# A change to a kernel

A Trainium2 kernel in raw Bass. Each change is traced through the code before it is run; then its result is given, and at the end why.

## The inputs

From the reference program:

~~~python
D_MODEL = 1024
BATCH = 1
SEQ = 128
DEPTH = 2
DEC_BATCH = 1
DEC_SEQ = 256
PAST_LEN = 128
GRID_W = 64
N_MIXERS = 2
N_LAYERS_A = (DEPTH + 1) // 2
N_LAYERS_B = DEPTH // 2
HD_A = 64
H_A = D_MODEL // (2 * HD_A)
H_B = 16
HD_B = D_MODEL // H_B
NA_KH = 8
NA_KW = 16
ROPE_BASE = 10000.0
N_GROUPS = 4
EXP_PER_GROUP = 8
N_EXPERTS = N_GROUPS * EXP_PER_GROUP
TOP_K = 2
D_EXPERT = 512
MOE_BLOCK = 128
Q_BLOCK = 128
LN_EPS = 1e-5
DEEPNORM_ALPHA = (2.0 * DEPTH) ** 0.25
DEEPNORM_BETA = (8.0 * DEPTH) ** -0.25
kernel_name = 'hybrid_diffattn_natten_hmoe_prefix_step'
_drawn_inputs = setup_inputs
def setup_inputs(seed: int = 0) -> dict:
    key = jax.random.key(seed)
    ks = jax.random.split(key, 26)
    f32 = jnp.float32
    D = D_MODEL
    def nrm(k, shape, scale):
        return jax.random.normal(k, shape, f32) * scale
    return {
        'x_prompt': nrm(ks[0], (BATCH, SEQ, D), 1.0),
        'x_sample': nrm(ks[1], (DEC_BATCH, DEC_SEQ, D), 1.0),
        'cache_a_k': nrm(ks[2], (DEC_BATCH, N_LAYERS_A, PAST_LEN, 2 * H_A, HD_A), 1.0),
        'cache_a_v': nrm(ks[3], (DEC_BATCH, N_LAYERS_A, PAST_LEN, H_A, 2 * HD_A), 1.0),
        'cache_b_k': nrm(ks[4], (DEC_BATCH, N_LAYERS_B, PAST_LEN, H_B, HD_B), 1.0),
        'cache_b_v': nrm(ks[5], (DEC_BATCH, N_LAYERS_B, PAST_LEN, H_B, HD_B), 1.0),
        'c': nrm(ks[6], (DEC_BATCH, D), 1.0),
        'c_ctx': nrm(ks[7], (D,), 1.0),
        'w_ada': nrm(ks[8], (DEPTH, D, 6 * D), 0.5 * D ** -0.5),
        'b_ada': nrm(ks[9], (DEPTH, 6 * D), 0.02),
        'ln_g': 1.0 + nrm(ks[10], (DEPTH, 2, D), 0.02),
        'ln_b': nrm(ks[11], (DEPTH, 2, D), 0.02),
        'w_qkv_a': nrm(ks[12], (N_LAYERS_A, D, 3 * D), D ** -0.5),
        'lam_a': nrm(ks[13], (N_LAYERS_A, 4, HD_A), 0.1),
        'subln_a': 1.0 + nrm(ks[14], (N_LAYERS_A, 2 * HD_A), 0.02),
        'w_o_a': nrm(ks[15], (N_LAYERS_A, D, D), DEEPNORM_BETA * D ** -0.5),
        'w_qkv_b': nrm(ks[16], (N_LAYERS_B, D, 3 * D), D ** -0.5),
        'rpb_b': nrm(ks[17], (N_LAYERS_B, H_B, 2 * NA_KH - 1, 2 * NA_KW - 1), 0.02),
        'w_o_b': nrm(ks[18], (N_LAYERS_B, D, D), DEEPNORM_BETA * D ** -0.5),
        'w_rg': nrm(ks[19], (DEPTH, D, N_GROUPS), D ** -0.5),
        'b_rg': nrm(ks[20], (DEPTH, N_GROUPS), 0.01),
        'w_re': nrm(ks[21], (DEPTH, D, N_EXPERTS), D ** -0.5),
        'b_re': nrm(ks[22], (DEPTH, N_EXPERTS), 0.01),
        'w_gate': nrm(ks[23], (DEPTH, N_EXPERTS, D, D_EXPERT), D ** -0.5),
        'w_up': nrm(ks[24], (DEPTH, N_EXPERTS, D, D_EXPERT), D ** -0.5),
        'w_down': nrm(ks[25], (DEPTH, N_EXPERTS, D_EXPERT, D), DEEPNORM_BETA * D_EXPERT ** -0.5),
    }
def setup_inputs(seed=0):
    import zlib
    import numpy as np
    out = dict(_drawn_inputs(seed))
    spreads = {}
    factors = {'cache_b_k': 6.238,
     'cache_b_v': 5.197,
     'lam_a': 8.0,
     'subln_a': 31.501,
     'rpb_b': 200.0,
     'b_rg': 54.463,
     'b_re': 64.0}
    for name, (base, spread) in spreads.items():
        noise = np.random.default_rng([zlib.crc32(name.encode()), seed]).standard_normal(out[name].shape)
        drawn = base * np.exp(spread * noise) if base else spread * noise
        out[name] = jnp.asarray(drawn.astype(out[name].dtype))
    for name, factor in factors.items():
        out[name] = (out[name] * factor).astype(out[name].dtype)
    return out
~~~

## The kernel

This version passes the check below. Parts that the changes do not touch are left out, as marked.

~~~python
from contextlib import ExitStack
import math
import numpy as np
import concourse.bass as bass
from concourse import mybir
P = 128
D = 1024
KD = D // P
NT = 3
LAYERS = 2
HEADS = 16
HD = 64
PAIRS = HEADS // 2
NE = 32
NG = 4
# ... lines 16 to 22 stand in the diff
GU, DN = 4, 2
POOL_CHUNKS = (3, 5)
CH = 2048
GRID_W = 64
NA_KH, NA_KW = 8, 16
ROWS = 256 // GRID_W
BM = 6
# ... lines 30 to 36 left out
F32R = mybir.dt.float32r
I32 = mybir.dt.int32
# ... lines 39 to 55 stand in the diff
    c[:, C_IOTA:C_IOTA + P] = p[None, :]
    c[:, C_TOK:C_TOK + NT] = p[:, None] + P * np.arange(NT)[None, :]
# ... lines 58 to 62 left out
    for i in range(2):
        c[:, C_ROPE + i * 64:C_ROPE + i * 64 + 32] = np.cos(ang[i])
        c[:, C_ROPE + i * 64 + 32:C_ROPE + i * 64 + 64] = np.sin(ang[i])
# ... lines 66 to 72 stand in the diff
                    w_rg, b_rg, w_re, b_re, w_gate, w_up, w_down, consts,
                    y_prompt, y_sample, new_a_k, new_a_v, new_b_k, new_b_v):
    ctx = ExitStack()
    with ctx:
        def sb(name, shape, dt=F32):
            return ctx.enter_context(nc.sbuf_tensor(name, shape, dt))
        def overlay(tensors):
            with ExitStack() as s:
                return [s.enter_context(nc.sbuf_tensor(n, shape, dt)) for n, shape, dt in tensors]
        def sem(name):
# ... lines 83 to 89 stand in the diff
        wr = sb("wr", [P, LAYERS, KD, NG + NE])
# ... lines 91 to 103 left out
        rstd = sb("rstd", [P, 8])
# ... lines 105 to 112 stand in the diff
        mrow, badb = overlay([("mrow", [2, 6 * D], F32), ("badb", [2, 6 * D], F32)])
# ... lines 114 to 128 stand in the diff
        prob = [hTf[:, 768 * (1 + i):768 * (2 + i)].rearrange("p (h n) -> p h n", h=2) for i in range(2)]
# ... lines 130 to 132 left out
        rt = kT[:, :, :].rearrange("p k n -> p (k n)")
        ypair = qkv[:, :, :].rearrange("p t n -> p (t n)").rearrange("p (s d) -> p s d", d=D)
        hank = o[:, :, :].rearrange("p t n -> p (t n)")
        ps_t = ctx.enter_context(nc.psum_tensor("ps", [P, 8 * 512], F32))
        ps = ps_t[:, :].rearrange("p (b n) -> p b n", b=8)
# ... lines 138 to 145 stand in the diff
        xmod = nc.dram_tensor("xmod", (NT * P, D), F32).ap()
        ybuf = nc.dram_tensor("ybuf", (TOPK * NT * P + BLK, D), F32).ap()
        bpad = nc.dram_tensor("bpad", (2, HEADS * BM, P), F32).ap()
        ld_small = sem("ld_small")
        ld_bada = sem("ld_bada")
        st_land = [sem(f"st_land{i}") for i in range(RING)]
# ... lines 152 to 156 left out
        mblk_saved = [sem(f"mblk_saved{i}") for i in range(3)]
# ... lines 158 to 164 left out
        h_rdy, hT_ps, hT_rdy = sem2("h_rdy"), sem2("hT_ps"), sem2("hT_rdy")
        qkv_done, qkv_ev = sem2("qkv_done"), sem2("qkv_ev")
        roped = sem("roped")
        qk_ps, qT_ev, kT_ev = sem2("qk_ps"), sem2("qT_ev"), sem2("kT_ev")
        sc_done, negm_rdy, exp_done, comb_done = sem2("sc_done"), sem2("negm_rdy"), sem2("exp_done"), sem2("comb_done")
        pT_done, pT_ev, pv_done, o_ev, o_rdy = sem2("pT_done"), sem2("pT_ev"), sem2("pv_done"), sem2("o_ev"), sem2("o_rdy")
        oT_ps, oT_rdy = sem2("oT_ps"), sem2("oT_rdy")
        xm_rdy, xmod_w, xT_ps, xT_rdy = sem2("xm_rdy"), sem2("xmod_w"), sem2("xT_ps"), sem2("xT_rdy")
# ... lines 173 to 184 stand in the diff
        QKV0 = [ADA, 2 * ADA + 18]
# ... lines 186 to 195 left out
        def wait_chunk(eng, n):
            eng.wait_ge(st_land[n % RING], 16 * (n // RING + 1))
        def table(eng, col, lo, hi):
            return eng.value_load(tabi[0:1, bass.ds(col, 1)] if not isinstance(col, int) else tabi[0:1, col:col + 1],
                                  min_val=lo, max_val=hi)
# ... lines 201 to 228 stand in the diff
                    sp.wait_ge(st_free, m * RING + s + 1)
# ... lines 230 to 233 left out
            def load_bias(b):
                if b:
                    sp.wait_ge(st_free, ada_end(b - 1))
                sp.dma_start(mbias[:, :], b_ada[1:2, b * 512:(b + 1) * 512]).then_inc(mbias_ld, 16)
            def load_ada(half):
                for i in range(6):
                    b = 6 * half + i
                    for c in range(2):
# ... lines 242 to 248 stand in the diff
                            raw[:, s, :].rearrange("p (k n) -> p k n", k=4),
# ... lines 250 to 255 left out
            for l in range(LAYERS):
# ... lines 257 to 265 left out
                for cidx, nk in enumerate(WO_K):
                    n = WO0[l] + cidx
                    sp.wait_ge(st_free, n + 1)
                    sp.dma_start(raw[:, n % RING, 0:nk * D].rearrange("p (k n) -> p k n", k=nk),
                                 wo[:, k:k + nk, :]).then_inc(st_land[n % RING], 16)
                    k += nk
                if l == 0:
# ... lines 273 to 291 stand in the diff
                    load(i - 1, range(GU, RING))
                    load(i, range(2, GU))
                load(n_act - 1, range(GU, RING))
                if l == 0:
                    load_ada(1)
        @block.gpsimd
        def _(pool):
            for hf in range(2):
                pool.dma_start(bpad[hf], consts[0:HEADS * BM, C_ZERO:C_ZERO + P]).then_inc(pad_zero, 16)
            pool.wait_ge(pad_zero, 32)
            for hf in range(2):
                pool.dma_start(bpad[hf].rearrange("(h m) n -> h m n", m=BM)[:, :, 48:48 + 2 * NA_KW - 1],
                               rpb_b[0, :, 5 - hf:5 - hf + BM, :]).then_inc(pad_done, 16)
# ... lines 305 to 319 left out
            for l in range(LAYERS):
# ... lines 321 to 323 left out
                if l == 1:
                    for r in range(2):
                        if r:
                            pool.wait_ge(flip_done, 6)
                        for hf in range(2):
                            src = bass.AP(tensor=bpad.tensor, offset=(hf * HEADS * BM + r * 8 * BM) * P,
# ... lines 330 to 341 left out
                if l == 1:
                    for i in range(3):
                        pool.wait_ge(mblk_saved[i], 64)
# ... lines 345 to 347 left out
                pool.wait_ge(xm_rdy[l], NT)
# ... lines 349 to 355 stand in the diff
                    pool.tensor_copy(idx[:, :], toki[:, bass.ds(b, 1)] if not isinstance(b, int) else toki[:, b:b + 1])\
# ... lines 357 to 361 left out
                def store(b):
# ... lines 363 to 401 stand in the diff
                pool.dma_start(ypair[:, 0:2 * NT, :], ybuf[0:2 * NT * P, :].rearrange("(s p) d -> p s d", p=P))\
# ... lines 403 to 405 left out
            for t in range(NT):
                pool.wait_ge(x_rdy[1], t + 1)
                dst = y_prompt[0] if t == 0 else y_sample[0, (t - 1) * P:t * P, :]
# ... lines 409 to 411 left out
        def _(act):
            small = 0
            def load(dst, src):
                nonlocal small
                act.dma_start(dst, src).then_inc(ld_small, 16)
# ... lines 417 to 423 stand in the diff
            load(x[:, 0, :], x_prompt[0])
# ... lines 425 to 446 left out
            for l in range(LAYERS):
# ... lines 448 to 497 left out
                rx = rt[:, 64:64 + 15]
# ... lines 499 to 561 stand in the diff
                if l == 0:
                    for b in range(6, 12):
                        take_ada(b)
        @block.tensor
# ... lines 566 to 571 stand in the diff
                    pe.wait_ge(st_land[s], (m + 1) * 16)
                    if s % 2 == 0:
                        pe.wait_ge(ada_evac, m * 3 + s // 2 + 1)
                    for kk in range(4):
                        k = 4 * (s % 2) + kk
                        ins = mm(ps[0:2, s // 2, :], cond[:, k, :], raw[:, s, kk * 512:(kk + 1) * 512],
                                 start=(k == 0), stop=(k == KD - 1))
                    ins.then_inc(st_free, 1)
            def ada_block(b):
# ... lines 581 to 583 left out
                for c in range(2):
                    n = ADA1[b // 6] + 2 * (b % 6) + c
                    wait_chunk(pe, n)
                    for kk in range(4):
                        k = 4 * c + kk
                        ins = mm(out, cond[:, k, :], raw[:, n % RING, kk * 512:(kk + 1) * 512],
# ... lines 590 to 594 left out
            def transpose_tiles(src, ready, done):
                for t in range(NT):
                    pe.wait_ge(ready, t + 1)
                    for k in range(KD):
                        ins = nc.tensor.transpose(tile_ps(t)[:, k * P:(k + 1) * P],
# ... lines 600 to 612 left out
            for l in range(LAYERS):
# ... lines 614 to 710 left out
                for t in range(NT):
                    for k in range(KD):
                        ins = mm(ps[:, 6, t * w36:(t + 1) * w36], hT[:, k, t * P:(t + 1) * P], wr[:, l, k, :],
# ... lines 714 to 723 left out
                for t in range(NT):
                    ins = mm(ps[0:NE, 5, 0:1], a_all[:, t, :], ones[:, 0:1], start=(t == 0), stop=(t == NT - 1))
                ins.then_inc(rt_pe[l], 1)
                pe.wait_ge(rt_dve[l], 3)
                mm(ps[0:NE, 4, 0:2], tri[0:NE, 0:NE], rt[0:NE, 600:602], start=True, stop=True)
# ... lines 729 to 799 stand in the diff
                transpose_x(0)
# ... lines 801 to 807 stand in the diff
                        ada_block(b)
                    pe.wait_ge(mblk_ev, 12)
        @block.vector
        def _(dve):
            v = nc.vector
            def chain(ins):
                dve.drain()
                return ins
# ... lines 816 to 824 stand in the diff
                    dve.wait_ge(st_free, m * RING + RING + 2 * i + 2)
                    at = bass.ds(m * 1536 + i * 512, 512)
                    v.tensor_tensor(mrow[:, at], ps[0:2, i, :], badb[:, at], ALU.add).then_inc(ada_evac, 1)
            dve.wait_ge(ld_small, 16 * (3 + 2 + 4 * LAYERS + 2))
            lv = lamb[:, :].rearrange("p (a b d) -> p a b d", a=2, b=2)
            chain(v.tensor_tensor(lv[:, :, 0, :], lv[:, :, 0, :], lv[:, :, 1, :], ALU.mult))
            v.tensor_reduce(lam[:, 0:2], lv[:, :, 0, :], AX, ALU.add).then_inc(lam_rdy, 1)
# ... lines 832 to 887 left out
            for l in range(LAYERS):
# ... lines 889 to 1007 left out
                def col(a, n):
                    return rt[:, a:a + n]
# ... lines 1010 to 1043 left out
                v.tensor_tensor(rx[:, :, NG], col(6, NT), col(3, NT), ALU.subtract).then_inc(rt_dve[l], 1)
                v.tensor_tensor(a_all, e1, e2, ALU.add).then_inc(rt_dve[l], 1)
# ... lines 1046 to 1054 stand in the diff
                dve.wait_ge(rt_pe[l], 3)
                first_b, ordn, last_b = rt[0:NE, 604:605], rt[0:NE, 605:606], rt[0:NE, 606:607]
                chain(v.tensor_copy(rt[0:NE, 604:606], ps[0:NE, 4, 0:2]))
# ... lines 1058 to 1066 stand in the diff
                sp_ = col(928, 96).rearrange("p (t e) -> p t e", t=NT)
# ... lines 1068 to 1070 left out
                for k, one in enumerate((e1, e2)):
                    chain(v.tensor_tensor(one, one, sp_, ALU.mult))
# ... lines 1073 to 1079 stand in the diff
                rowf = col(2032, 2 * NT)
                for k in range(TOPK):
                    v.tensor_scalar(rowf.rearrange("p (t k) -> p t k", k=TOPK)[:, :, k], cst[:, C_TOK:C_TOK + NT],
# ... lines 1083 to 1090 stand in the diff
                dve.wait_ge(rt_pe[l], 4)
# ... lines 1092 to 1107 stand in the diff
                chain(v.tensor_tensor(col(9, NT), col(9, NT), col(12, NT), ALU.mult))
# ... lines 1109 to 1162 stand in the diff
                for t in range(NT):
# ... lines 1164 to 1191 left out
~~~

## The check

Each version is built for the chip and then run in the instruction-level simulator with its race detector on. The run must end, and the outputs must be finite and agree with the reference within bounds. A version can fail by a data race, a semaphore race, a deadlock, NaN or inf, wrong values, a read of memory that it has not written, or a refusal by the build. The simulator fills memory that was never written with NaN and refuses most reads of bytes that still belong to an earlier tile.

## Change 1, to the kernel above

~~~diff
--- before.py
+++ after.py
@@ -16,7 +16,11 @@
 EPG = NE // NG
 DE = 512
 TOPK = 2
-BLK = 64
+G = 4
+BLK = P // G
+W = 2 * DE // G
+WD = D // G
+MT = W // P
 NB = (NT * P * TOPK + NE * (BLK - 1)) // BLK
 NBX = NB + 2
 RING = 6
@@ -39,17 +43,18 @@
 ACT = mybir.ActivationFunctionType
 ALU = mybir.AluOpType
 AX = mybir.AxisListType.X
-C_ID, C_II, C_FLIP, C_TRI, C_ONE, C_IOTA, C_TOK, C_ROPE, C_WIN, C_ZERO, C_THR = np.cumsum(
-    [0, P, BLK, P, P, P, P, NT, 2 * 2 * 32, GRID_W, P]).tolist()
-C_N = C_THR + 8
-T_LIST, T_ORD, T_FIRST, T_NACT, T_NBLK = 0, 32, 32 + 48, 32 + 96, 32 + 97
+NTHR = NT * P // BLK
+C_ID, C_POS, C_FLIP, C_TRI, C_ONE, C_IOTA, C_TOK, C_ROPE, C_WIN, C_THR, C_SPARE, C_PIECE, C_ZERO = np.cumsum(
+    [0, P, P, P, P, P, P, NT, 2 * 2 * 32, GRID_W, NTHR, 1, 1]).tolist()
+C_N = C_ZERO + P
+T_LIST, T_START, T_ORD, T_NACT, T_NBLK = 0, 32, 64, 64 + 64, 64 + 65
 T_LAST = T_NBLK + 1
 T_N = T_LAST + 1
 def constants():
     c = np.zeros((P, C_N), np.float32)
     p = np.arange(P)
     c[p, C_ID + p] = 1.0
-    c[p, C_II + p % BLK] = 1.0
+    c[:, C_POS:C_POS + P] = p[None, :] % BLK
     c[p, C_FLIP + (p // 64) * 64 + 63 - p % 64] = 1.0
     c[:, C_TRI:C_TRI + P] = p[:, None] < p[None, :]
     c[:, C_ONE:C_ONE + P] = 1.0
@@ -66,7 +71,9 @@
     q, k = p[:, None] % 64, np.arange(GRID_W)[None, :]
     start = np.clip(q - NA_KW // 2, 0, GRID_W - NA_KW)
     c[:, C_WIN:C_WIN + GRID_W] = np.where((k >= start) & (k < start + NA_KW), 0.0, -BIG)
-    c[:, C_THR:C_THR + 6] = BLK * np.arange(6)[None, :]
+    c[:, C_THR:C_THR + NTHR] = BLK * np.arange(NTHR)[None, :]
+    c[:, C_SPARE] = TOPK * NT * P + 1 + p % BLK
+    c[:, C_PIECE] = p // BLK
     return c
 def backbone_kernel(nc, x_prompt, x_sample, cache_a_k, cache_a_v, cache_b_k, cache_b_v, c, c_ctx,
                     w_ada, b_ada, ln_g, ln_b, w_qkv_a, lam_a, subln_a, w_o_a, w_qkv_b, rpb_b, w_o_b,
@@ -83,7 +90,7 @@
             return ctx.enter_context(nc.semaphore(name))
         def sem2(name):
             return [sem(f"{name}_{l}") for l in range(LAYERS)]
-        cst = sb("cst", [P, C_N])
+        cst = sb("cst", [P, C_ZERO])
         x = sb("x", [P, NT, D])
         raw = sb("raw", [P, RING, CH])
         modb = sb("modb", [P, 4, D])
@@ -105,8 +112,8 @@
         mbias = sb("mbias", [1, 512])
         gatew = sb("gatew", [P, 2, NT])
         sloti = sb("sloti", [P, 2 * NT], I32)
-        rowi = sb("rowi", [BLK, NBX], I32)
-        idy = sb("idy", [BLK, 1], I32)
+        rowi = sb("rowi", [P, NBX], I32)
+        idy = sb("idy", [P, 1], I32)
         toki = sb("toki", [BLK, NBX], I32)
         idx = sb("idx", [BLK, 1], I32)
         tabi = sb("tabi", [1, T_N], I32)
@@ -114,15 +121,13 @@
         qkv, hT, qT, kT, kctx, vctx, o = overlay([
             ("qkv", [P, NT, 3 * D], F32), ("hT", [P, KD, NT * P], F32), ("qT", [P, KD, NT * P], F32),
             ("kT", [P, KD, 4 * P], F32), ("kctx", [P, D], F32), ("vctx", [P, D], F32), ("o", [P, NT, D], F32)])
-        wh, wl = overlay([("wh", [P, RING, CH], F32R), ("wl", [P, RING, CH], F32R)])
         sb("large_region", [P, 2 * RING * CH])
         rope, t1 = overlay([("rope", [P, 4, 512], F32), ("t1", [P, D], F32)])
-        (mst,) = overlay([("mst", [2, 3, 512], F32)])
         (btab,) = overlay([("btab", [P, HEADS * BM * GRID_W], F32)])
-        xs, hs, xg, gsb, usb, sg, hm, yl, yo = overlay([
-            ("xs", [P, KD, 2 * BLK], F32R), ("hs", [P, 4, 2 * BLK], F32R), ("xg", [BLK, D], F32),
-            ("gsb", [P, DE], F32), ("usb", [P, DE], F32), ("sg", [P, 4 * BLK], F32), ("hm", [P, 4 * BLK], F32),
-            ("yl", [BLK, D], F32), ("yo", [BLK, D], F32)])
+        yo, xs, xg, gu, sg, hm, _, mst = overlay([
+            ("yo", [P, WD], F32), ("xs", [P, KD, BLK], F32), ("xg", [BLK, D], F32), ("gu", [P, W], F32),
+            ("sg", [P, MT, 64], F32), ("hm", [P, MT, 64], F32),
+            ("small_gap", [P, 3072 - (WD + KD * BLK + D + W + 2 * MT * 64)], F32), ("mst", [2, 3, 512], F32)])
         sb("small_region", [P, 6144])
         hTf = hT[:, :, :].rearrange("p k n -> p (k n)")
         s_sb = hTf[:, 0:768].rearrange("p (h n) -> p h n", h=2)
@@ -138,8 +143,7 @@
         def tile_ps(t):
             return ps_t[:, 1024 * t:1024 * (t + 1)]
         ident = cst[:, C_ID:C_ID + P]
-        ident64 = cst[0:BLK, C_ID:C_ID + BLK]
-        stack2 = cst[:, C_II:C_II + BLK]
+        ident_blk = cst[0:BLK, C_ID:C_ID + BLK]
         ones = cst[:, C_ONE:C_ONE + P]
         tri = cst[:, C_TRI:C_TRI + P]
         mdram = nc.dram_tensor("mdram", (LAYERS, 2, 6 * D), F32).ap()
@@ -173,12 +177,10 @@
         rt_pe, rt_dve, rt_act = sem2("rt_pe"), sem2("rt_dve"), sem2("rt_act")
         tab_rdy, tok_rdy = sem2("tab_rdy"), sem2("tok_rdy")
         moe_land = [[sem(f"moe_land{l}_{i}") for i in range(RING)] for l in range(LAYERS)]
-        gu_high, gu_used, dn_high, dn_used = sem2("gu_high"), sem2("gu_used"), sem2("dn_high"), sem2("dn_used")
-        gu_rest, up_rest, dn_rest, dn2_rest = sem2("gu_rest"), sem2("up_rest"), sem2("dn_rest"), sem2("dn2_rest")
+        gu_used, dn_used = sem2("gu_used"), sem2("dn_used")
         idx_rdy, idy_rdy, gath, xg_used = sem2("idx_rdy"), sem2("idy_rdy"), sem2("gath"), sem2("xg_used")
-        xsh_rdy, xsl_rdy = sem2("xsh_rdy"), sem2("xsl_rdy")
-        g_rdy, u_rdy, gut_done, sg_rdy, hm_rdy = sem2("g_rdy"), sem2("u_rdy"), sem2("gut_done"), sem2("sg_rdy"), sem2("hm_rdy")
-        hh_rdy, hl_rdy, yo_rdy, y_wr = sem2("hh_rdy"), sem2("hl_rdy"), sem2("yo_rdy"), sem2("y_wr")
+        xs_rdy, gu_ev, ht_done, sg_rdy, hm_rdy = sem2("xs_rdy"), sem2("gu_ev"), sem2("ht_done"), sem2("sg_rdy"), sem2("hm_rdy")
+        yo_rdy, y_wr = sem2("yo_rdy"), sem2("y_wr")
         pool_steps, pe_steps = sem("pool_steps"), sem("pe_steps")
         yg_ld, x_rdy = sem2("yg_ld"), sem2("x_rdy")
         ADA = 24
@@ -201,28 +203,13 @@
         def wait_apart(eng, step, s, value):
             eng.wait_ge(s, value)
             eng.sem_inc(step, 1)
-        def high(l, s, e):
-            return (gu_high[l], e * GU + s + 1) if s < GU else (dn_high[l], e * DN + (s - GU + 1))
-        def rest(l, s, e):
-            if s < 3:
-                return gu_rest[l], e * 3 + (s + 4)
-            return (up_rest, dn_rest, dn2_rest)[s - 3][l], e + 2
-        def chunk_use(l, s, b):
-            return (gu_used[l], b * GU + (s + 1 - GU)) if s < GU else (dn_used[l], b * DN + (s + 1 - GU - DN))
-        def rests(eng, unit, l, b, ordn, chunks):
-            for s in chunks:
-                eng.wait_ge(*high(l, s, ordn))
-                if not (isinstance(b, int) and b == 0):
-                    eng.wait_ge(*chunk_use(l, s, b))
-                unit.tensor_tensor(wl[:, s, :], raw[:, s, :], wh[:, s, :].bitcast(F32), ALU.subtract)\
-                    .then_inc((gu_rest, gu_rest, gu_rest, up_rest, dn_rest, dn2_rest)[s][l], 1)
+        def taken(l, s, start):
+            return (gu_used[l], start * 2 + (s // 2 + 1)) if s < GU else (dn_used[l], start * 2 + (s - GU + 1))
+        def read_up(b):
+            return b * 2 + 4
         block = ctx.enter_context(nc.Block())
         @block.sync
         def _(sp):
-            def taken(l, s, i):
-                if s < 3:
-                    return gu_rest[l], i * 3 + (s + 1)
-                return (up_rest, dn_rest, dn2_rest)[s - 3][l], i + 1
             with sp.Fori(0, 4) as m:
                 for s in range(RING):
                     col = m * 1536 + (s // 2) * 512
@@ -242,7 +229,7 @@
                         n = ADA1[half] + 2 * i + c
                         s = n % RING
                         if half and i < 3:
-                            sp.wait_ge(*taken(0, s, n_act))
+                            sp.wait_ge(*taken(0, s, n_blk))
                         else:
                             sp.wait_ge(st_free, n + 1)
                         sp.dma_start(
@@ -273,19 +260,27 @@
                     load_ada(0)
                 sp.wait_ge(tab_rdy[l], 1)
                 n_act = table(sp, T_NACT, 2, NE)
+                n_blk = table(sp, T_NBLK, 24, NB)
                 def load(i, chunks):
                     e = table(sp, T_LIST + i, 0, NE - 1)
+                    start = table(sp, T_START + i, 0, NB)
                     for s in chunks:
                         if s >= GU or isinstance(i, int):
                             sp.wait_ge(st_free, MOE0[l] + s + 1)
                         if not isinstance(i, int):
-                            sp.wait_ge(*taken(l, s, i))
-                        w = (w_gate, w_up, w_down)[s // 2]
-                        src = w[l, bass.ds(e, 1)]
-                        kk = KD if s < GU else 4
-                        part = kk // 2
-                        src = src.rearrange("a (p k) n -> p (a k) n", k=kk)[:, part * (s % 2):part * (s % 2 + 1), :]
-                        sp.dma_start(raw[:, s, :].rearrange("p (k n) -> p k n", k=part), src).then_inc(moe_land[l][s], 16)
+                            sp.wait_ge(*taken(l, s, start))
+                        if s < GU:
+                            src = (w_gate, w_up)[s % 2][l, bass.ds(e, 1)]
+                            src = src.rearrange("a (p k) n -> p (a k) n", k=KD)[:, 4 * (s // 2):4 * (s // 2) + 4, :]
+                            dst = raw[:, s, :].rearrange("p (k n) -> p k n", k=4)
+                        else:
+                            src = w_down[l, bass.ds(e, 1)]
+                            if G == 4:
+                                src = src.rearrange("a (g p m) n -> p (a g) m n", g=2, m=2)[:, s - GU, :, :]
+                            else:
+                                src = src.rearrange("a (p m) n -> p (a m) n", m=4)[:, 2 * (s - GU):2 * (s - GU) + 2, :]
+                            dst = raw[:, s, :].rearrange("p (m n) -> p m n", m=2)
+                        sp.dma_start(dst, src).then_inc(moe_land[l][s], 16)
                 load(0, range(GU))
                 with sp.Fori(1, n_act) as i:
                     load(i, range(2))
@@ -349,7 +344,7 @@
                 pool.dma_start(xmod.rearrange("(t p) d -> p t d", p=P), qkv[:, :, 0:D]).then_inc(xmod_w[l], 16)
                 pool.wait_ge(tok_rdy[l], 1)
                 pool.wait_ge(tab_rdy[l], 1)
-                n_blk = table(pool, T_NBLK, 12, NB)
+                n_blk = table(pool, T_NBLK, 24, NB)
                 pool.wait_ge(xmod_w[l], 16)
                 pool.wait_ge(out_done, 32 * (l + 1))
                 def gather(b):
@@ -363,39 +358,25 @@
                     wait_apart(pool, pool_steps, yo_rdy[l], b + 2)
                     pool.tensor_copy(idy[:, :], rowi[:, bass.ds(b, 1)]).then_inc(idy_rdy[l], 1)
                     wait_apart(pool, pool_steps, idy_rdy[l], b + 1)
-                    pool.indirect_dma_start(out=ybuf, out_offset=bass.IndirectOffsetOnAxis(ap=idy[:, 0:1], axis=0),
+                    pool.indirect_dma_start(out=ybuf.rearrange("r (j w) -> (r j) w", j=G),
+                                            out_offset=bass.IndirectOffsetOnAxis(ap=idy[:, 0:1], axis=0),
                                             in_=yo[:, :], in_offset=None).then_inc(y_wr[l], 16)
                 def next_gather(b):
                     pool.wait_ge(xg_used[l], b + 1)
                     pool.wait_ge(gath[l], (b + 1) * 16)
                     gather(b + 1)
-                def split_ahead(b):
-                    ord_next = table(pool, T_ORD + 1 + b, 0, NE - 1)
-                    first_next = table(pool, T_FIRST + 1 + b, 0, 1)
-                    with pool.If(first_next > 0):
-                        rests(pool, nc.gpsimd, l, b + 1, ord_next, [3])
-                def split_own(b):
-                    ordn = table(pool, T_ORD + b, 0, NE - 1)
-                    first = table(pool, T_FIRST + b, 0, 1)
-                    with pool.If(first > 0):
-                        rests(pool, nc.gpsimd, l, b, ordn, [5])
                 gather(0)
-                rests(pool, nc.gpsimd, l, 0, 0, [3])
                 next_gather(0)
-                rests(pool, nc.gpsimd, l, 0, 0, [5])
                 next_gather(1)
                 if l == 0:
                     pool.wait_ge(mod_used, 2)
                     for i in range(3):
                         pool.wait_ge(mblk_saved[i], 32)
                     load_mod(1, 0)
-                split_ahead(0)
                 with pool.Fori(1, n_blk) as b:
-                    split_own(b)
                     next_gather(b + 1)
                     store(b - 1)
-                    split_ahead(b)
-                store(table(pool, T_LAST, 11, NB - 1))
+                store(table(pool, T_LAST, 23, NB - 1))
                 wait_apart(pool, pool_steps, gath[l], n_blk * 16 + 32)
                 wait_apart(pool, pool_steps, y_wr[l], n_blk * 16)
                 load_ln(l, 1)
@@ -417,7 +398,7 @@
                 small += 16
             load(condr[:, 0, :], c_ctx.rearrange("(p k) -> p k", k=KD))
             load(condr[:, 1, :], c[0].rearrange("(p k) -> p k", k=KD))
-            load(cst[:, :], consts)
+            load(cst[:, :], consts[:, 0:C_ZERO])
             act.wait_ge(ld_small, small)
             act.activation(cond[:, :, :].rearrange("p k c -> p c k"), condr[:, :, :], ACT.Silu).then_inc(cond_rdy, 1)
             act.dma_start(badb[:, :], b_ada[0:1, :].to_broadcast([2, 6 * D])).then_inc(ld_bada, 16)
@@ -499,63 +480,20 @@
                 act.wait_ge(rt_dve[l], 1)
                 act.activation(rx, rx, ACT.Exp).then_inc(rt_act[l], 1)
                 act.wait_ge(tab_rdy[l], 1)
-                n_blk = table(act, T_NBLK, 12, NB)
-                def split_high(b, ordn, chunks):
-                    for s in chunks:
-                        act.wait_ge(moe_land[l][s], (ordn + 1) * 16)
-                        if not (isinstance(b, int) and b == 0):
-                            act.wait_ge(*chunk_use(l, s, b))
-                        act.activation(wh[:, s, :], raw[:, s, :], ACT.Copy).then_inc(gu_high[l] if s < GU else dn_high[l], 1)
-                def x_high(b):
-                    act.wait_ge(xg_used[l], b + 1)
-                    act.activation(xs[:, :, 0:BLK], ps[:, 0, :].rearrange("p (k n) -> p k n", k=KD), ACT.Copy)\
-                        .then_inc(xsh_rdy[l], 1)
-                def hidden(b):
-                    act.wait_ge(gut_done[l], b * 2 + 1)
-                    if not (isinstance(b, int) and b == 0):
-                        act.wait_ge(hm_rdy[l], b)
-                    act.activation(sg[:, :], ps[:, 3, 0:4 * BLK], ACT.Silu).then_inc(sg_rdy[l], 1)
-                    act.wait_ge(hm_rdy[l], b + 1)
-                    act.activation(hs[:, :, 0:BLK], hm[:, :].rearrange("p (k n) -> p k n", k=4), ACT.Copy)\
-                        .then_inc(hh_rdy[l], 1)
+                n_blk = table(act, T_NBLK, 24, NB)
                 def body(b):
                     later = not isinstance(b, int)
-                    act.wait_ge(*chunk_use(l, 1, b + 1))
+                    act.wait_ge(gu_used[l], read_up(b))
                     if later:
-                        act.wait_ge(gut_done[l], b * 2 - 1)
-                    act.activation(gsb[:, :], ps[:, 1, :], ACT.Copy).then_inc(g_rdy[l], 1)
-                    ord_next = table(act, T_ORD + 1 + b, 0, NE - 1)
-                    first_next = table(act, T_FIRST + 1 + b, 0, 1)
-                    with act.If(first_next > 0):
-                        split_high(b + 1, ord_next, range(2))
+                        act.wait_ge(ht_done[l], b)
+                    act.activation(gu[:, :], ps[:, 1, 0:W], ACT.Copy).then_inc(gu_ev[l], 1)
+                    act.wait_ge(ht_done[l], b + 1)
                     if later:
-                        ordn = table(act, T_ORD + b, 0, NE - 1)
-                        first = table(act, T_FIRST + b, 0, 1)
-                        with act.If(first > 0):
-                            split_high(b, ordn, [4])
-                    else:
-                        split_high(b, 0, [4])
-                    act.wait_ge(*chunk_use(l, 3, b + 1))
-                    if later:
-                        act.wait_ge(gut_done[l], b * 2)
-                    act.activation(usb[:, :], ps[:, 2, :], ACT.Copy).then_inc(u_rdy[l], 1)
-                    if later:
-                        with act.If(first > 0):
-                            split_high(b, ordn, [5])
-                    else:
-                        split_high(b, 0, [5])
-                    x_high(b + 1)
-                    hidden(b)
-                    with act.If(first_next > 0):
-                        split_high(b + 1, ord_next, range(2, GU))
-                act.wait_ge(xmod_w[l], 16)
-                act.wait_ge(rt_dve[l], 1)
-                split_high(0, 0, range(GU))
+                        act.wait_ge(hm_rdy[l], b)
+                    act.activation(sg[:, :, :], ps[:, 3, 0:MT * P].rearrange("p (m n) -> p m n", m=MT)[:, :, 0:64],
+                                   ACT.Silu).then_inc(sg_rdy[l], 1)
                 if l == 0:
                     take_ada(5)
-                    for i in range(3):
-                        act.wait_ge(mblk_saved[i], 32)
-                x_high(0)
                 body(0)
                 with act.Fori(1, n_blk) as b:
                     body(b)
@@ -566,6 +504,9 @@
         def _(pe):
             mm = nc.tensor.matmul
             pe.sem_inc(st_free, RING)
+            for l in range(LAYERS):
+                pe.sem_inc(gu_used[l], 2)
+                pe.sem_inc(dn_used[l], 2)
             pe.wait_ge(cond_rdy, 1)
             with pe.Fori(0, 4) as m:
                 for s in range(RING):
@@ -729,71 +670,66 @@
                 mm(ps[:, 3, 0:NE], rt[0:NE, 640:768], tri[0:NE, 0:NE], start=True, stop=True).then_inc(rt_pe[l], 1)
                 pe.wait_ge(rt_dve[l], 4)
                 mm(ps[0:1, 2, T_LIST:T_LIST + NE], cst[0:NE, C_TOK:C_TOK + 1], rt[0:NE, 800:832], start=True, stop=True)
-                mm(ps[0:1, 2, T_ORD:T_ORD + 48], rt[0:NE, 605:606], rt[0:NE, 832:880], start=True, stop=True)
-                mm(ps[0:1, 2, T_FIRST:T_FIRST + 48], rt[0:NE, 601:602], rt[0:NE, 880:928], start=True, stop=True)
+                mm(ps[0:1, 2, T_START:T_START + NE], rt[0:NE, 604:605], rt[0:NE, 800:832], start=True, stop=True)
+                mm(ps[0:1, 2, T_ORD:T_ORD + 64], rt[0:NE, 605:606], rt[0:NE, 2304:2368], start=True, stop=True)
                 mm(ps[0:1, 2, T_NACT:T_NACT + 1], rt[0:NE, 601:602], ones[0:NE, 0:1], start=True, stop=True)
                 mm(ps[0:1, 2, T_NBLK:T_NBLK + 1], rt[0:NE, 600:601], ones[0:NE, 0:1], start=True, stop=True)\
                     .then_inc(rt_pe[l], 1)
                 pe.wait_ge(rt_dve[l], 5)
                 for i in range(2 * NT):
-                    ins = mm(ps[0:BLK, 1, 0:NBX], rt[:, 1200 + i * BLK:1200 + (i + 1) * BLK],
-                             rt[:, 1600 + i * NBX:1600 + (i + 1) * NBX], start=(i == 0), stop=(i == 2 * NT - 1))
+                    ins = mm(ps[:, 1, 0:NBX], rt[:, 2400 + i * P:2400 + (i + 1) * P],
+                             rt[:, 3200 + i * NBX:3200 + (i + 1) * NBX], start=(i == 0), stop=(i == 2 * NT - 1))
                 ins.then_inc(rt_pe[l], 1)
                 pe.wait_ge(tab_rdy[l], 1)
                 pe.wait_ge(tok_rdy[l], 1)
-                n_blk = table(pe, T_NBLK, 12, NB)
+                n_blk = table(pe, T_NBLK, 24, NB)
                 def transpose_x(b):
                     wait_apart(pe, pe_steps, gath[l], (b + 1) * 16)
                     for k in range(KD):
                         ins = nc.tensor.transpose(ps[:, 0, k * BLK:(k + 1) * BLK],
-                                                  xg[:, :].rearrange("p (c k) -> p k c", k=KD)[:, k, :], ident64)
+                                                  xg[:, :].rearrange("p (c k) -> p k c", k=KD)[:, k, :], ident_blk)
                     ins.then_inc(xg_used[l], 1)
-                def gate_or_up(b, ordn, i):
-                    for s in range(2 * i, 2 * i + 2):
-                        pe.wait_ge(*high(l, s, ordn))
-                        pe.wait_ge(*rest(l, s, ordn))
-                        if s % 2 == 0 and not isinstance(b, int):
-                            pe.wait_ge((g_rdy, u_rdy)[i][l], b)
+                def gate_up(b, ordn):
+                    pe.wait_ge(xs_rdy[l], b + 1)
+                    if not isinstance(b, int):
+                        pe.wait_ge(gu_ev[l], b)
+                    for half in range(2):
+                        for s in (2 * half, 2 * half + 1):
+                            pe.wait_ge(moe_land[l][s], ordn * 16 + 16)
                         for kk in range(4):
-                            k = 4 * (s % 2) + kk
-                            for part in (wh, wl):
-                                ins = mm(ps[:, 1 + i, :], xs[:, k, :], part[:, s, kk * 512:(kk + 1) * 512],
-                                         start=(k == 0 and part is wh), stop=(k == KD - 1 and part is wl))
+                            k = 4 * half + kk
+                            for j in range(G):
+                                at = kk * DE + (j % (G // 2)) * W
+                                ins = mm(ps[j * BLK:(j + 1) * BLK, 1, 0:W], xs[:, k, :],
+                                         raw[:, 2 * half + j // (G // 2), at:at + W], start=(k == 0), stop=(k == KD - 1))
                         ins.then_inc(gu_used[l], 1)
+                def transpose_h(b):
+                    pe.wait_ge(gu_ev[l], b + 1)
+                    if not isinstance(b, int):
+                        pe.wait_ge(hm_rdy[l], b)
+                    for m in range(MT):
+                        ins = nc.tensor.transpose(ps[:, 3, m * P:(m + 1) * P],
+                                                  gu[:, :].rearrange("p (c m) -> p m c", m=MT)[:, m, :], ident)
+                    ins.then_inc(ht_done[l], 1)
                 def down(b, ordn):
-                    pe.wait_ge(hh_rdy[l], b + 1)
-                    pe.wait_ge(hl_rdy[l], b + 1)
+                    pe.wait_ge(hm_rdy[l], b + 1)
                     pe.wait_ge(yo_rdy[l], b + 1)
-                    for s in range(GU, RING):
-                        pe.wait_ge(*high(l, s, ordn))
-                        pe.wait_ge(*rest(l, s, ordn))
-                        for jj in range(2):
-                            j = 2 * (s - GU) + jj
-                            for hf in range(2):
-                                for part in (wh, wl):
-                                    ins = mm(ps[:, 5 + hf, :], hs[:, j, :],
-                                             part[:, s, jj * D + hf * 512:jj * D + (hf + 1) * 512],
-                                             start=(j == 0 and part is wh), stop=(j == 3 and part is wl))
+                    for c in range(2):
+                        pe.wait_ge(moe_land[l][GU + c], ordn * 16 + 16)
+                        for q in range(2):
+                            part, m = (c, q) if G == 4 else (0, 2 * c + q)
+                            for j in range(G):
+                                ins = mm(ps[j * BLK:(j + 1) * BLK, 5, 0:WD], hm[:, m, part * BLK:(part + 1) * BLK],
+                                         raw[:, GU + c, q * D + j * WD:q * D + (j + 1) * WD],
+                                         start=(c + q == 0), stop=(c + q == 2))
                         ins.then_inc(dn_used[l], 1)
                 def body(b):
                     later = not isinstance(b, int)
-                    ordn = table(pe, T_ORD + b, 0, NE - 1) if later else 0
-                    pe.wait_ge(xsh_rdy[l], b + 1)
-                    pe.wait_ge(xsl_rdy[l], b + 1)
-                    gate_or_up(b, ordn, 0)
+                    gate_up(b, table(pe, T_ORD + b, 0, NE - 1) if later else 0)
+                    transpose_x(b + 1)
                     if later:
                         down(b - 1, table(pe, T_ORD - 1 + b, 0, NE - 1))
-                    gate_or_up(b, ordn, 1)
-                    for i, (src, ready) in enumerate(((gsb, g_rdy), (usb, u_rdy))):
-                        pe.wait_ge(ready[l], b + 1)
-                        if later:
-                            pe.wait_ge((sg_rdy, hm_rdy)[i][l], b)
-                        for j in range(4):
-                            ins = mm(ps[:, 3 + i, j * BLK:(j + 1) * BLK],
-                                     src[:, :].rearrange("p (c j) -> p j c", j=4)[:, j, :], stack2, start=True, stop=True)
-                        ins.then_inc(gut_done[l], 1)
-                        if i == 0:
-                            transpose_x(b + 1)
+                    transpose_h(b)
                 if l == 0:
                     ada_block(5)
                     pe.wait_ge(mblk_ev, 5)
@@ -801,7 +737,7 @@
                 body(0)
                 with pe.Fori(1, n_blk) as b:
                     body(b)
-                last_blk = table(pe, T_LAST, 11, NB - 1)
+                last_blk = table(pe, T_LAST, 23, NB - 1)
                 down(last_blk, table(pe, T_ORD + last_blk, 0, NE - 1))
                 if l == 0:
                     for b in range(6, 12):
@@ -816,9 +752,6 @@
             dve.sem_inc(ada_evac, 3)
             for l in range(LAYERS):
                 dve.sem_inc(yo_rdy[l], 1)
-                dve.sem_inc(gu_rest[l], 3)
-                for s in (up_rest, dn_rest, dn2_rest):
-                    dve.sem_inc(s[l], 1)
             dve.wait_ge(ld_bada, 16)
             with dve.Fori(0, 4) as m:
                 for i in range(3):
@@ -1046,9 +979,9 @@
                 dve.wait_ge(rt_pe[l], 2)
                 cnt = rt[0:NE, 590:591]
                 chain(v.tensor_copy(cnt, ps[0:NE, 5, 0:1]))
-                chain(v.tensor_scalar(rt[0:NE, 592:598], cst[0:NE, C_THR:C_THR + 6], cnt, None, ALU.is_lt))
-                chain(v.tensor_reduce(rt[0:NE, 600:601], rt[0:NE, 592:598], AX, ALU.add))
-                v.tensor_copy(rt[0:NE, 601:602], rt[0:NE, 592:593])
+                chain(v.tensor_scalar(rt[0:NE, 608:608 + NTHR], cst[0:NE, C_THR:C_THR + NTHR], cnt, None, ALU.is_lt))
+                chain(v.tensor_reduce(rt[0:NE, 600:601], rt[0:NE, 608:608 + NTHR], AX, ALU.add))
+                v.tensor_copy(rt[0:NE, 601:602], rt[0:NE, 608:609])
                 v.tensor_scalar(rt[0:NE, 640:768], cst[0:NE, C_ONE:C_ONE + P], rt[0:NE, 600:601], None, ALU.mult)
                 dve.drain()
                 dve.sem_inc(rt_dve[l], 1)
@@ -1058,9 +991,8 @@
                 v.tensor_tensor(last_b, first_b, rt[0:NE, 600:601], ALU.add)
                 used = rt[0:NE, 601:602]
                 v.tensor_scalar(rt[0:NE, 800:832], iota[0:NE, 0:NE], ordn, used, ALU.is_equal, ALU.mult)
-                v.tensor_scalar(rt[0:NE, 880:928], iota[0:NE, 0:48], first_b, used, ALU.is_equal, ALU.mult)
-                chain(v.tensor_scalar(rt[0:NE, 832:880], iota[0:NE, 0:48], first_b, None, ALU.is_ge))
-                v.scalar_tensor_tensor(rt[0:NE, 832:880], iota[0:NE, 0:48], last_b, rt[0:NE, 832:880],
+                chain(v.tensor_scalar(rt[0:NE, 2304:2368], iota[0:NE, 0:64], first_b, None, ALU.is_ge))
+                v.scalar_tensor_tensor(rt[0:NE, 2304:2368], iota[0:NE, 0:64], last_b, rt[0:NE, 2304:2368],
                                        ALU.is_lt, ALU.mult)
                 dve.drain()
                 dve.sem_inc(rt_dve[l], 1)
@@ -1073,7 +1005,7 @@
                     chain(v.tensor_reduce(col(1184, 2 * NT).rearrange("p (t k) -> p t k", k=2)[:, :, k], one, AX, ALU.add))
                 chain(v.tensor_copy(sloti[:, :], col(1184, 2 * NT)))
                 si = rt[:, 2000:2000 + 12].bitcast(I32)
-                v.tensor_single_scalar(si[:, 0:6], sloti[:, :], 6, op=ALU.arith_shift_right)
+                v.tensor_single_scalar(si[:, 0:6], sloti[:, :], BLK.bit_length() - 1, op=ALU.arith_shift_right)
                 chain(v.tensor_single_scalar(si[:, 6:12], sloti[:, :], BLK - 1, op=ALU.bitwise_and))
                 sf = col(2016, 12)
                 chain(v.tensor_copy(sf, si))
@@ -1083,8 +1015,8 @@
                                     1.0 + k * NT * P, None, ALU.add)
                 dve.drain()
                 for i in range(2 * NT):
-                    v.tensor_scalar(col(1200 + i * BLK, BLK), iota[:, 0:BLK], sf[:, 6 + i:7 + i], None, ALU.is_equal)
-                    v.tensor_scalar(col(1600 + i * NBX, NBX), iota[:, 0:NBX], sf[:, i:i + 1],
+                    v.tensor_scalar(col(2400 + i * P, P), cst[:, C_POS:C_POS + P], sf[:, 6 + i:7 + i], None, ALU.is_equal)
+                    v.tensor_scalar(col(3200 + i * NBX, NBX), iota[:, 0:NBX], sf[:, i:i + 1],
                                     rowf[:, i:i + 1], ALU.is_equal, ALU.mult)
                 dve.drain()
                 dve.sem_inc(rt_dve[l], 1)
@@ -1092,16 +1024,15 @@
                 chain(v.tensor_scalar(tabi[:, T_LAST:T_N], ps[0:1, 2, T_NBLK:T_NBLK + 1], -1.0, None, ALU.add))
                 v.tensor_copy(tabi[:, 0:T_LAST], ps[0:1, 2, 0:T_LAST]).then_inc(tab_rdy[l], 1)
                 dve.wait_ge(rt_pe[l], 5)
-                val, empty, half = (rt[0:BLK, 2048 + i * NBX:2048 + (i + 1) * NBX] for i in range(3))
-                chain(v.tensor_scalar(val, ps[0:BLK, 1, 0:NBX], -1.0, None, ALU.add))
+                val, empty, half = (rt[:, 3600 + i * NBX:3600 + (i + 1) * NBX] for i in range(3))
+                chain(v.tensor_scalar(val, ps[:, 1, 0:NBX], -1.0, None, ALU.add))
                 chain(v.tensor_scalar(empty, val, 0.0, None, ALU.is_lt))
-                chain(v.tensor_scalar(half, cst[0:BLK, C_TOK:C_TOK + 1].to_broadcast([BLK, NBX]),
-                                      float(TOPK * NT * P + 1), None, ALU.add))
-                chain(v.tensor_tensor(half, half, empty, ALU.mult))
-                chain(v.tensor_tensor(rowi[:, :], val, half, ALU.add))
+                chain(v.tensor_scalar(half, empty, cst[:, C_SPARE:C_SPARE + 1], None, ALU.mult))
+                chain(v.tensor_tensor(half, half, val, ALU.add))
+                chain(v.tensor_scalar(rowi[:, :], half, float(G), cst[:, C_PIECE:C_PIECE + 1], ALU.mult, ALU.add))
                 chain(v.tensor_scalar(half, val, float(NT * P), float(NT * P), ALU.is_ge, ALU.mult))
                 chain(v.tensor_tensor(val, val, half, ALU.subtract))
-                v.tensor_scalar(toki[:, :], val, 0.0, None, ALU.max).then_inc(tok_rdy[l], 1)
+                v.tensor_scalar(toki[:, :], val[0:BLK, :], 0.0, None, ALU.max).then_inc(tok_rdy[l], 1)
                 dve.wait_ge(rt_act[l], 1)
                 chain(v.tensor_reduce(col(9, NT), rx[:, :, 0:NG], AX, ALU.add))
                 chain(v.tensor_scalar(col(12, NT), rx[:, :, NG], 1.0, None, ALU.add))
@@ -1109,54 +1040,34 @@
                 chain(v.reciprocal(gatew[:, 0, :], col(9, NT)))
                 chain(v.tensor_tensor(gatew[:, 1, :], gatew[:, 0, :], rx[:, :, NG], ALU.mult))
                 dve.wait_ge(tab_rdy[l], 1)
-                last_blk = table(dve, T_LAST, 11, NB - 1)
-                def split_rest(b, ordn, chunks):
-                    rests(dve, v, l, b, ordn, [s for s in chunks if s not in POOL_CHUNKS])
-                def x_rest(b):
-                    dve.wait_ge(xsh_rdy[l], b + 1)
-                    v.tensor_tensor(xs[:, :, BLK:2 * BLK], ps[:, 0, :].rearrange("p (k n) -> p k n", k=KD),
-                                    xs[:, :, 0:BLK].bitcast(F32), ALU.subtract).then_inc(xsl_rdy[l], 1)
-                def y_sum(b):
-                    dve.wait_ge(*chunk_use(l, RING - 1, b + 1))
-                    chain(v.tensor_copy(yl[:, :], ps_t[BLK:P, 5 * 512:7 * 512]))
+                n_blk = table(dve, T_NBLK, 24, NB)
+                def take_x(b):
+                    dve.wait_ge(xg_used[l], b + 1)
+                    v.tensor_copy(xs[:, :, :], ps[:, 0, 0:KD * BLK].rearrange("p (k n) -> p k n", k=KD))\
+                        .then_inc(xs_rdy[l], 1)
+                def hidden(b):
+                    dve.wait_ge(sg_rdy[l], b + 1)
+                    if not isinstance(b, int):
+                        dve.wait_ge(dn_used[l], b * 2 + 2)
+                    v.tensor_tensor(hm[:, :, :], sg[:, :, :],
+                                    ps[:, 3, 0:MT * P].rearrange("p (m n) -> p m n", m=MT)[:, :, 64:128],
+                                    ALU.mult).then_inc(hm_rdy[l], 1)
+                def take_y(b):
+                    dve.wait_ge(dn_used[l], b * 2 + 4)
                     if not (isinstance(b, int) and b == 0):
                         dve.wait_ge(y_wr[l], b * 16)
-                    v.tensor_tensor(yo[:, :], ps_t[0:BLK, 5 * 512:7 * 512], yl[:, :], ALU.add).then_inc(yo_rdy[l], 1)
-                def hidden(b):
-                    dve.wait_ge(sg_rdy[l], b + 1)
-                    dve.wait_ge(gut_done[l], b * 2 + 2)
-                    if not (isinstance(b, int) and b == 0):
-                        dve.wait_ge(hh_rdy[l], b)
-                        dve.wait_ge(hl_rdy[l], b)
-                    v.tensor_tensor(hm[:, :], sg[:, :], ps[:, 4, 0:4 * BLK], ALU.mult).then_inc(hm_rdy[l], 1)
-                    dve.wait_ge(hh_rdy[l], b + 1)
-                    v.tensor_tensor(hs[:, :, BLK:2 * BLK], hm[:, :].rearrange("p (k n) -> p k n", k=4),
-                                    hs[:, :, 0:BLK].bitcast(F32), ALU.subtract).then_inc(hl_rdy[l], 1)
-                def body(b, before=None):
-                    ord_next = table(dve, T_ORD + 1 + b, 0, NE - 1)
-                    first_next = table(dve, T_FIRST + 1 + b, 0, 1)
-                    with dve.If(first_next > 0):
-                        split_rest(b + 1, ord_next, range(2))
-                    if before is not None:
-                        ordn = table(dve, T_ORD + b, 0, NE - 1)
-                        first = table(dve, T_FIRST + b, 0, 1)
-                        with dve.If(first > 0):
-                            split_rest(b, ordn, range(GU, RING))
-                    else:
-                        split_rest(b, 0, range(GU, RING))
-                    x_rest(b + 1)
+                    v.tensor_copy(yo[:, :], ps[:, 5, 0:WD]).then_inc(yo_rdy[l], 1)
+                take_x(0)
+                take_x(1)
+                hidden(0)
+                take_x(2)
+                take_y(0)
+                hidden(1)
+                with dve.Fori(2, n_blk) as b:
+                    take_x(b + 1)
+                    take_y(b - 1)
                     hidden(b)
-                    if before is not None:
-                        y_sum(before)
-                    with dve.If(first_next > 0):
-                        split_rest(b + 1, ord_next, range(2, GU))
-                split_rest(0, 0, range(GU))
-                x_rest(0)
-                body(0)
-                body(1, 0)
-                with dve.Fori(1, last_blk) as b:
-                    body(b + 1, b)
-                y_sum(last_blk)
+                take_y(table(dve, T_LAST, 23, NB - 1))
                 if l == 0:
                     fold(l, 1)
                 dve.wait_ge(yg_ld[l], 16)
~~~

### Trace

1. Hunks in order.
 - Constants: BLK 64→32, G=4, W=256, WD=256, MT=2, so NB=(768+992)//32=55 and NBX=57. C_POS, C_SPARE, C_PIECE and NTHR=12 are added, and T_START replaces T_FIRST.
 - Buffers: `cst` stops at C_ZERO, `rowi`/`idy` grow to 128 rows, `wh`/`wl` go, and the small overlay is redrawn with `mst` behind a gap.
 - Semaphores: the `*_high` and `*_rest` families go. `gu_used` and `dn_used` now release `raw` through `taken(l, s, start)`.
 - SP: `load` reads `start` and changes source views; `load_ada(1)` waits on n_blk.
 - Pool: splitting goes, and the scatter writes quarter rows.
 - ACT: copies bank 1 to `gu` and applies Silu on bank 3.
 - PE: `sem_inc` seeds of 2, routing matmuls, four column tiles in banks 1 and 5, transposes into bank 3.
 - DVE: routing columns move, `take_x` and `take_y` are new, and `hidden` is rewritten.

2. Layout of the small overlay: WD 256 + xs 256 + xg 1024 + gu 256 + sg 128 + hm 128 = 2048 floats, the gap is 1024, and `mst` lies at 3072 to 4608 of 6144. The removed ACT waits on `mblk_saved` guarded `xs` against `mst`; these no longer share bytes. Closed.

3. Do the routing columns fit `rt` (8*512 = 4096)? 2400+768=3168; 3200+6*57=3542; 3600+3*57=3771; 2304+64=2368. The threshold flags use 608 to 620, clear of 600–607 and 640. Table columns are 0–31, 32–63, 64–127, 128, 129, matching the three PE outputs. Disjoint.

4. Math of a block. For slot `2*half + j//2`, j=0,1 reads gate and j=2,3 reads up, at `kk*DE + (j%2)*256`. The load puts gate in slots 0 and 2, up in 1 and 3, with k 0–3 then 4–7. Transposing `gu` with `(c m)` puts hidden unit part*256+2c+m on partition c, which is the `(g p m)` view of w_down with g=slot, m=q. Outputs start at partitions 0, 32, 64, 96, which the Trainium skill's TensorE page names as the legal column tiles. The PSUM page makes first-matmul clearing per bank and quadrant, so the four open groups are independent. Closed.

5. PSUM hand-offs. Bank 1: `gate_up` waits `gu_ev >= b`, ACT waits `gu_used >= 2b+4`, which is the seed 2 plus 2(b+1). Bank 3: PE waits `hm_rdy >= b`; DVE reads after `sg_rdy`, so after ACT. Bank 0: `transpose_x(b+1)` follows `gate_up(b)`, which waited `xs_rdy >= b+1`. Bank 5: `down` waits `yo_rdy >= b+1`, and `take_y` waits `dn_used >= 2b+4`. No collision there.

6. `hm` reuse: in the loop `hidden(b)` waits `dn_used >= 2b+2`, that is down(b-1) finished; `hidden(1)` comes after `take_y(0)`, which waits `dn_used >= 4`, that is down(0) finished. `gu` reuse: ACT waits `ht_done >= b`. `xs` reuse: `take_x(b+1)` waits `xg_used >= b+2`, an increment on PE after gate_up(b)'s matmuls. Closed by in-order matmul completion.

7. Does `taken` count correctly? `gu_used` is 2 + 2*start when block start-1 ends; its half h gives 2*start + h + 1, exactly what `taken` asks. `dn_used` agrees in the same way. So the slot is released only when the *last* block of the previous expert has read it. Formerly the release was `gu_rest[l], i*3 + (s+1)`, met when the expert's chunk had been split into `wh`/`wl`, once per expert. The meaning moved from per expert to per block.

8. Does SP's issue order survive that? The loop body is unchanged: `load(i, range(2))`, then `load(i - 1, range(GU, RING))`, then `load(i, range(2, GU))`. Thus expert i-1's down weights are issued only after the wait for gate/up slots 0 and 1 of expert i.
 - Expert 0 with 1 block: start_1=1, wait `gu_used >= 3`, met in gate_up(0). Down loads then issue. Runs.
 - Expert 0 with 2 blocks: start_1=2, wait `gu_used >= 5`: 2+2+1, met in the first half of gate_up(1). PE reaches this before `down(0)` in `body(1)`. Runs.
 - Expert 0 with 3 blocks: start_1=3, wait `gu_used >= 7`, needing the first half of gate_up(2). PE order is body(1): gate_up(1) (value 6), `transpose_x(2)`, `down(0, ...)`. `down(0)` waits `moe_land[l][4] >= 16`, which SP has not issued, since it stands at `gu_used >= 7`. PE cannot reach gate_up(2). A cycle.

9. For any expert i-1 with start s and k blocks, followed by another: the wait is 2(s+k)+1, met in gate_up(s+k-1); its down weights are needed by down(s), inside body(s+1) after gate_up(s+1). For k>=3 the cycle closes. Can other engines break it? Only PE increments `gu_used`, and only SP issues these loads. No.

10. Does k>=3 occur? It needs an expert with more than 64 of the 768 assignments, where the mean is 24. The bias draws are enlarged: b_rg has spread about 0.54 and b_re about 0.64, against token logits of spread near 1, and the sample's shift from `c` adds a common offset to 256 tokens. With a group of 100 to 170 tokens and a favoured expert chosen by half or more of them, a count above 64 is expected in at least one of 64 expert slots over two layers. The last active expert alone is exempt, as nothing follows it. The selection lines are left out, so the counts cannot be fixed exactly.

11. Remaining places. `load_ada(1)` waits 2*n_blk+1 or +2 and the finals are 2*n_blk+2: met. `take_x(2)` before `hidden(1)` needs only transpose_x(2) in body(1). `first`-table reads are gone everywhere shown. `ident_blk` is 32 by 32 for 32-row `xg`.

12. Weighing: data layout, banks and counts hold. The fault is the SP order against the later slot release: the run stops once an expert with three or more blocks is followed by another, with PE in `down` and SP on `gu_used`. It depends on routing, but skewed biases make it likely. The forecast is a deadlock.

Verdict before the run: it deadlocks (chance of passing: 10 in 100).

### Result

The version deadlocked.

~~~text
DeadlockException: Deadlock detected!
simulate(): machine quiescent with 40 timeline(s) still parked — deadlock:
  Core 0: PE waits for SP, SP waits for PE.
  The program has branches, so an instruction said to be still to come may never run.
  Core 0: PE is stuck at I-2605 (Matmult, kernel.py:722): moe_land0_4 (Sem190) is 64 and must be >= 80. SP I-318 (DMACop
~~~

## Trying a fix

Steps 8 and 9 found this cycle. PE's `down` needs `moe_land0_4 >= 80`, the fifth active expert's weights; 64 means four landed. The SP line is cut at I-318. The repair must issue the down loads of `i - 1` before any wait for `i`'s gate slots.

~~~diff
--- before.py
+++ after.py
@@ -284,7 +284,6 @@
                 load(0, range(GU))
                 with sp.Fori(1, n_act) as i:
-                    load(i, range(2))
                     load(i - 1, range(GU, RING))
-                    load(i, range(2, GU))
+                    load(i, range(GU))
                 load(n_act - 1, range(GU, RING))
                 if l == 0:
~~~

The down loads of `i - 1` now wait only for `down(start - 1)`, which PE reaches after a `gate_up` whose weights SP has already issued. The gate and up waits for `i` then need only blocks whose down weights are on their way, so any block count works. No count or buffer changes. The remaining risk is a race or wrong value later than the stop, in layer 1 or in left-out lines; the traced counts make that the smaller chance. Chance of passing: 84 in 100.

The patched version passed the check.

The run confirms that the kernel ends with right outputs; the patched version was not run on a chip. The reorder cures the fault and adds no wait. It gives up an overlap: after a one-block expert, slots 0 and 1 are refilled only behind `down` of the block before. The forecast's "now wait only for `down(start - 1)`" is inexact: those loads also keep `sp.wait_ge(st_free, MOE0[l] + s + 1)`, met before the blocks begin.

## Why change 1 failed

Rule, from the code: SP issues its loads in program order, so a load placed behind a wait must not be one that PE needs in order to meet that wait.

The same order was safe before, because `gu_rest` released slots 0 and 1 once per expert, when the chunk had been split into `wh` and `wl`.

A chip would hang too: the debugging page lists unsatisfiable semaphore waits as a cause of hangs (not run).

The trace in hindsight. The forecast was right; steps 7 to 9 decided it and hold. One slip stands in step 3: it speaks of three PE outputs, but five matmuls write the table in bank 2, one for each of the five ranges it lists; nothing turns on it.

Step 10 rested on a guess about the drawn counts and on left-out selection lines. The results bear it out: an expert followed by another had three or more blocks, so more than 64 assignments, likely the one of ordinal 4 in layer 0. Of the places closed in steps 2 to 7 and 11, the patched version keeps all the lines, and it passes the check. The trace named no second fault.

To carry over. When a buffer's release moves from an early copy to the last use of its data, recheck the order in which the loading queue issues: run an owner with one, two and three blocks, and see whether a load that the consumer needs first stands behind a wait for that consumer's last block.
